# A change to a kernel

A Trainium2 kernel in raw Bass. Each change is traced through the code before it is run; then its result is given, and at the end why.

## The inputs

From the reference program:

~~~python
D_MODEL = 1024
BATCH = 1
SEQ = 256
DEPTH = 2
CHUNK = 64
N_A_LAYERS = DEPTH // 2
N_B_LAYERS = DEPTH - N_A_LAYERS
SSM_EXPAND = 2
D_INNER = SSM_EXPAND * D_MODEL
SSM_HEAD_DIM = 64
SSM_HEADS = D_INNER // SSM_HEAD_DIM
SSM_GROUPS = 8
SSM_HEADS_PER_GROUP = SSM_HEADS // SSM_GROUPS
D_STATE = 128
D_CONV = 4
CONV_DIM = D_INNER + 2 * SSM_GROUPS * D_STATE
D_IN_PROJ = 2 * D_INNER + 2 * SSM_GROUPS * D_STATE + SSM_HEADS
DT_MIN = 1e-3
DT_MAX = 1e-1
SB_HEADS = 16
SB_HEAD_DIM = D_MODEL // SB_HEADS
SB_WIDTH = SB_HEADS * SB_HEAD_DIM
Q_BLOCK = 128
D_FF = 4 * D_MODEL
DEEPNORM_ALPHA = (2 * DEPTH) ** 0.25
DEEPNORM_BETA = (8 * DEPTH) ** -0.25
LN_EPS = 1e-5
RMS_EPS = 1e-5
DEPTH_2 = 1
H_A = 8
HD_A = 64
W_A = H_A * HD_A
MOBA_BLOCK = 256
MOBA_TOPK = 3
Q_CHUNK = 64
NUM_BUCKETS = 32
MAX_EXACT = NUM_BUCKETS // 2
MAX_DISTANCE = 128
H_B = 4
HD_B = 128
W_B = H_B * HD_B
CONV_K = 4
DN_CHUNK = 64
N_GROUPS = 4
EXPERTS_PER_GROUP = 8
TOPK_IN_GROUP = 2
D_FF_EXPERT = 256
def setup_inputs(seed=0):
    out = dict(first_inputs(seed))
    for name, value in second_inputs(seed + 1).items():
        if name != "x":
            out[name + "_2"] = value
    return out
def setup_inputs(seed=0):
    import zlib
    import numpy as np
    out = dict(_drawn_inputs(seed))
    spreads = {}
    factors = {'ssm_conv_b': 3.473,
     'rel_bias_2': 3.225,
     'final_norm_w_2': 7.716,
     'norm1_w_2': 8.0,
     'norm2_w_2': 5.204,
     'b_mod_2': 3.135,
     'onorm_w_2': 8.0,
     'b_rg_2': 8.0,
     'b_re_2': 45.626}
    for name, (base, spread) in spreads.items():
        noise = np.random.default_rng([zlib.crc32(name.encode()), seed]).standard_normal(out[name].shape)
        drawn = base * np.exp(spread * noise) if base else spread * noise
        out[name] = jnp.asarray(drawn.astype(out[name].dtype))
    for name, factor in factors.items():
        out[name] = (out[name] * factor).astype(out[name].dtype)
    return out
~~~

## The kernel

This version passes the check below. Parts that the changes do not touch are left out, as marked.

~~~python
from contextlib import ExitStack
import concourse.bass as bass
from concourse import mybir
F32 = mybir.dt.float32
F32R = mybir.dt.float32r
ACT = mybir.ActivationFunctionType
ALU = mybir.AluOpType
AX_X = mybir.AxisListType.X
P = 128
T = 256
TT = T // P
D = 1024
KD = D // P
# ... lines 14 to 17 left out
NEG = -1e30
D_INNER = 2048
# ... lines 20 to 28 left out
RING = 4
# ... lines 30 to 38 left out
CONST = {}
# ... lines 40 to 44 left out
CONST_W = _n
# ... lines 46 to 50 left out
COLS_W = _n
ROWS = {}
# ... lines 53 to 57 left out
ROWS_W = _n
SMALL_W = 76
# ... lines 60 to 75 left out
def build(nc, x, weights, small, consts, levels, onehot, cols, rows, ln_rows, rms_rows, b_mod, rel_bias, out):
    with ExitStack() as ctx:
        def at(name, kib, shape, dt=F32):
            return nc.alloc_sbuf_tensor_at(name, shape, dt, offset=16512 + int(kib * 1024))
# ... lines 80 to 82 left out
        PS = ctx.enter_context(nc.psum_tensor("banks", [P, 8, 512], F32))
# ... lines 84 to 90 left out
        const = at("const", 120, [P, CONST_W])
        col = at("col", 124.25, [P, COLS_W])
        row = at("row", 125.25, [P, ROWS_W])
# ... lines 94 to 97 left out
        triu_ones = const[:, slice(*CONST["triu_ones"])]
        triu, ones = triu_ones[:, 0:128], triu_ones[:, 128:256]
        mask_neg = const[:, slice(*CONST["mask_neg"])]
        later = const[:, slice(*CONST["later"])]
        before = const[:, slice(*CONST["before"])]
        rank = const[:, slice(*CONST["rank"])]
        cc = {n: col[:, a:b] for n, (a, b) in COLS.items()}
        rr = {n: row[:, a:b] for n, (a, b) in ROWS.items()}
# ... lines 106 to 111 left out
        sx, st, su, sv = tiny[:, 128:192], tiny[:, 192:256], tiny[:, 256:320], tiny[:, 320:384]
        sw = at("softplus_ln", 202.75, [P, 64])[:, :]
        dt_all = at("dt", 202.25, [P, 64])[:, :]
        da_all = at("da", 202.5, [P, 64])[:, :]
        small_raw = at("w_small", 188, [P, KD * SMALL_W])
        small_hi = at("w_small_hi", 203, [P, KD * SMALL_W], F32R)
        small_lo = at("w_small_lo", 205.375, [P, KD * SMALL_W], F32R)
        wsh = small_hi[:, :].rearrange("p (k n) -> p k n", k=KD)
        wsl = small_lo[:, :].rearrange("p (k n) -> p k n", k=KD)
        xbcT = at("xbcT", 136, [P, 32, T])
        zT = at("zT", 168, [P, XT_TILES, T])
# ... lines 123 to 128 stand in the diff
        ysq = [at(f"y_sq{b}", 116 + 2 * b, [P, 2, T]) for b in range(2)]
# ... lines 130 to 215 left out
        S = Signals()
        raw_ready = [S[f"raw_ready{j}"] for j in range(RING)]
        def bank(n, m=1):
# ... lines 219 to 221 left out
        block = ctx.enter_context(nc.Block())
# ... lines 223 to 234 stand in the diff
                             ).then_inc(raw_ready[j], 16)
            with sp.Fori(1, UNITS // RING) as q:
                for j in range(RING):
                    load(q, j)
            for j in range(UNITS % RING):
                load(UNITS // RING, j)
            for t in range(TT):
                sp.wait_ge(S["fin_ready"], t + 1)
                sp.dma_start(out[t * P:(t + 1) * P, :], fin[:, t, :]).then_inc(S["out_done"], 16)
            sp.wait_ge(S["out_done"], 16 * TT)
        @block.scalar
        def _(act):
            A = act.activation
            step = Steps(act, S["act_step"])
            def split(q, j):
                if isinstance(q, int) and 4 * q + j >= UNITS:
                    return
                act.wait_ge(raw_ready[j], 16 * q + 16)
                wait(act, S["unit_done"], 4 * q + j - 3)
                A(hi[j][:, :], raw[j][:, :], ACT.Copy).then_inc(S["w_hi_done"], 1)
            def to_T(r, banks=4):
                for n in range(4):
                    act.wait_ge(S["tr_done"], 4 * r + n + 1)
                    A(hTh[:, 4 * (n % 2):4 * (n % 2) + 4, n // 2 * P:(n // 2 + 1) * P],
                      tr_bank(n, banks + n), ACT.Copy).then_inc(S["tr_hi"], 1)
            def softplus(n, ready, before=0):
                act.wait_ge(S[ready[0]], ready[1])
                step(A(st[:, 0:n], sx[:, 0:n], ACT.Abs))
# ... lines 263 to 278 stand in the diff
                for c in range(2):
# ... lines 280 to 284 left out
                split(i + 1, j)
                act.wait_ge(S["conv_done"], 4 * i + j + 1)
                A(xbcT[:, bass.ds(8 * i + 2 * j, 2), :], acc[j % 2][:, :, :], ACT.Silu).then_inc(S["silu_done"], 1)
            with act.Fori(0, 4) as i:
# ... lines 289 to 300 stand in the diff
                A(ysq[g % 2][:, :, :], zT[:, 2 * g:2 * g + 2, :], ACT.Square).then_inc(S["sq_done"], 1)
            def y_high(g):
                for c in range(2):
                    act.wait_ge(S["yn_done"], 2 * g + c + 1)
                    A(yTh[:, c, g, :], zT[:, 2 * g + c, :], ACT.Copy).then_inc(S["yhi"], 1)
            for hp in range(PAIRS):
                g = hp // 2
                if hp % 2 == 0:
                    act.wait_ge(S["cb_mm"], g + 1)
                    wait(act, S["m_ready"], 2 * g - 2)
                    A(cbs[g % 2][:, :], PS[:, g % 2, 0:384], ACT.Copy).then_inc(S["cb_read"], 1)
                act.wait_ge(S["d_read"], hp + 1)
                A(dec[hp % 3][:, :, :], dec[hp % 3][:, :, :], ACT.Exp).then_inc(S["exp_done"], 1)
# ... lines 314 to 363 left out
            for n in range(8):
# ... lines 365 to 367 left out
                A(dst[:, 2 * (n % 4):2 * (n % 4) + 2, :], PS[:, n % 4, :].rearrange("p (c t) -> p c t", c=2),
                  ACT.Copy, scale=scale).then_inc(S["kq_read"], 1)
                split(q + 1, j)
            for c in range(2):
# ... lines 372 to 375 left out
                for t in range(TT):
                    A(V[:, t, 512 * c:512 * c + 512], PS[:, 4 + 2 * c + t, :], ACT.Copy).then_inc(S["v_read"], 1)
                split(q + 1, j)
            def o_high(p):
                act.wait_ge(S["sb_o"], p + 1)
                A(oTh[:, p, :], PS[:, 6 + p % 2, 0:T], ACT.Copy).then_inc(S["oT_hi_done"], 1)
            for p in range(SB_PAIRS):
# ... lines 383 to 389 left out
                if p >= 1:
                    act.wait_ge(S["sb_lw"], p)
                    A(wbuf[(p - 1) % 2][:, :, :], wbuf[(p - 1) % 2][:, :, :], ACT.Exp).then_inc(S["sb_w"], 1)
# ... lines 393 to 395 left out
            A(wbuf[1][:, :, :], wbuf[1][:, :, :], ACT.Exp).then_inc(S["sb_w"], 1)
# ... lines 397 to 400 left out
            to_T(3, 0)
# ... lines 402 to 412 left out
                    A(pre[:, t, :], h[:, t, :], ACT.Square, accum_out=ms8[:, t:t + 1]).then_inc(S["rms_sq"], 1)
# ... lines 414 to 423 stand in the diff
                A((qaT, kaT)[n // 2][:, 2 * (n % 2):2 * (n % 2) + 2, :],
                  PS[:, n, :].rearrange("p (c t) -> p c t", c=2), ACT.Copy, scale=(0.125, 1.0)[n // 2]
                  ).then_inc(S["qk_read"], 1)
                split(q + 1, j)
# ... lines 428 to 430 left out
            for t in range(TT):
                A(va[:, t, :], PS[:, 4 + t, :], ACT.Copy).then_inc(S["v_read"], 1)
            split(q + 1, j)
            for n in range(6):
                q, j = unit(FIRST["conv2"], n)
                act.wait_ge(S["unit_done"], 4 * q + j + 1)
                for c in range(2):
                    w = cc["conv2_w"][:, 4 * (2 * n + c) + 3:4 * (2 * n + c) + 4]
                    A(acc2[n % 2][:, c, :], PS[:, n % 4, c * T:(c + 1) * T], ACT.Copy, scale=w
# ... lines 440 to 458 left out
            def probT(n):
                act.wait_ge(S["s_tr"], n + 1)
                wait(act, S["s_o"], n - 1)
                A(pTb[n % 2][:, :], PS[:, 2 + n % 2, 0:384], ACT.Copy).then_inc(S["s_pT"], 1)
            def ya_high(p):
                act.wait_ge(S["s_o"], 2 * p + 2)
                A(yaTh[:, p, :], PS[:, 4 + p % 2, 0:T], ACT.Copy).then_inc(S["ya_hi"], 1)
            for n in range(H_A):
                act.wait_ge(S["s_max"], n + 1)
                wait(act, S["s_tr"], n - 1)
                for c, (a, b) in enumerate(((0, P), (P, 384))):
                    A(prob[n % 2][:, a:b], PS[:, n % 2, a:b], ACT.Exp, bias=nmx[:, 2 * n + c:2 * n + c + 1],
# ... lines 471 to 475 left out
            probT(H_A - 1)
# ... lines 477 to 483 stand in the diff
                d = LT[:, 4 * t:4 * t + 4, :]
                A(d, d, ACT.Exp).then_inc(S["dec_exp"], 1)
            for t in range(TT):
                act.wait_ge(S["n_tr"], t + 1)
                A(NT[:, 4 * t:4 * t + 4, :], tr_bank(0, 6 + t), ACT.Copy).then_inc(S["n_read"], 1)
            for m in range(1, 7):
                for t in range(TT):
# ... lines 491 to 493 left out
                    A(Ub[:, 4 * t:4 * t + 4, :], tr_bank(0, t), ACT.Copy).then_inc(S["u_read"], 1)
            for n, dst, b in ((1, vn0, 6), (2, S1, 7), (3, R, 2)):
                act.wait_ge(S["vn_mm"], n)
                A(dst[:, :, :], tr_bank(0, b), ACT.Copy).then_inc(S["vn_sb"], 1)
            for t in range(TT):
                act.wait_ge(S["o_mm"], t + 1)
                A(ob[:, t, :], PS[:, 3 + t, :], ACT.Copy).then_inc(S["o_part"], 1)
            for t in range(TT):
                act.wait_ge(S["yb_tr"], t + 1)
                A(ybTh[:, :, t * P:(t + 1) * P], tr_bank(0, 5 + t), ACT.Copy).then_inc(S["yb_hi"], 1)
# ... lines 504 to 514 left out
            A(rsc[:, 10:12], rsc[:, 10:12], ACT.Exp).then_inc(S["small_act"], 1)
            b = FIRST["moe"]
            def moe(nt):
# ... lines 518 to 526 left out
                def group_high(g):
                    for c in range(2):
                        act.wait_ge(S["tr_done"], 28 + 2 * g + c + 1)
                        A(hgh[:, 4 * c:4 * c + 4, :], tr_bank(0, 7), ACT.Copy).then_inc(S["tr_hi"], 1)
# ... lines 531 to 534 left out
                def group(g):
                    for n in range(8):
# ... lines 537 to 545 left out
                        if n >= 1:
                            q, s = unit(b, 3 * n + 1, g, 24)
                            split(q + 1, s)
# ... lines 549 to 552 left out
                    split(q + 1, s)
                if nt == 1:
                    for n in range(2):
                        act.wait_ge(S["sct_mm"], n + 1)
                        A(scatter[:, 2 * n:2 * n + 2, :], PS[:, 5 + n, :].rearrange("p (g t) -> p g t", g=2), ACT.Copy
# ... lines 558 to 560 left out
                with act.Fori(1, 3) as g:
                    group(g)
# ... lines 563 to 569 stand in the diff
            with act.Else():
                moe(2)
            rms(2)
        @block.tensor
        def _(pe):
# ... lines 575 to 597 left out
            def to_T(r, source, ready, value, banks=4, per=1):
                for n in range(4):
                    t, k = n // 2, 4 * (n % 2)
                    if k == 0:
                        pe.wait_ge(S[ready], value + per * t)
                    for c in range(4):
                        last = pe.transpose(tr_bank(n, banks + n)[:, c, :], source[:, t, (k + c) * P:(k + c + 1) * P],
                                            ident)
                    last.then_inc(S["tr_done"], 1)
                pe.wait_ge(S["tr_lo"], 4 * r + 4)
# ... lines 608 to 623 stand in the diff
                in_unit(0, j)
            with pe.Fori(1, 5) as i:
# ... lines 626 to 631 stand in the diff
            da = da_all.rearrange("p (t n) -> p t n", t=TT)
# ... lines 633 to 639 stand in the diff
                wait(pe, S["x_read"], n - 3)
                t, k = n // 4, 4 * (n % 4)
                for c in range(4):
                    last = pe.transpose(tr_bank(n, 4 + n % 4)[:, c, :], xbcT[:, k + c, t * P:(t + 1) * P], ident)
# ... lines 644 to 649 stand in the diff
                mm(PS[:, g % 2, 0:256], b[:, 0:P], c, start=True, stop=True)
                mm(PS[:, g % 2, 256:384], b[:, P:T], c[:, P:T], start=True, stop=True).then_inc(S["cb_mm"], 1)
# ... lines 652 to 660 stand in the diff
                wait(pe, S["y_read"], hp - 1)
# ... lines 662 to 793 left out
            to_T(3, h, "h_ready", 5, 0)
# ... lines 795 to 797 left out
            to_T(4, hn, "hn_ready", 1)
            pe.wait_ge(S["mod_read"], 8)
            small_product([PS[:, 6, 0:8], PS[:, 6, 8:16]], 32, 8).then_inc(S["small_mm"], 1)
            pe.wait_ge(S["tab_in"], 32)
            pe.wait_ge(S["pool_init"], 1 + 1)
            mm(PS[0:H_A, 7, 0:TABLE_W], relb[:, :], tabs[:, 0:TABLE_W], start=True, stop=True
               ).then_inc(S["small_mm"], 1)
# ... lines 805 to 807 left out
                unit_N(*unit(FIRST["va"], n), hT, 4 * n, 4, [[PS[:, 4 + t, :] for t in range(TT)]], n == 0, n == 1)
# ... lines 809 to 815 stand in the diff
            for n in range(8):
# ... lines 817 to 861 left out
            last.then_inc(S["small_mm"], 1)
            pe.wait_ge(S["g_done"], 1)
            pe.wait_ge(S["ya_lo"], 4)
            for t in range(TT):
                last = mm(PS[:, 1, 4 * t:4 * t + 4], triu, gdec[:, 4 * t:4 * t + 4], start=True, stop=True)
            last.then_inc(S["small_mm"], 1)
            for t in range(TT):
                for n in range(H_B):
                    last = mm(PS[:, 4 + t, n * P:(n + 1) * P], gdec[:, 4 * t + n:4 * t + n + 1].to_broadcast([P, P]),
# ... lines 871 to 877 stand in the diff
                    last = mm(PS[:, b, (n % 2) * T + t * P:(n % 2) * T + (t + 1) * P],
                              l2r[:, 2 * n + t:2 * n + t + 1].to_broadcast([P, P]), ident, start=True, stop=True)
# ... lines 880 to 951 left out
            small_product([PS[:, 0, 0:36], PS[:, 0, 64:100]], 40, 36).then_inc(S["small_mm"], 1)
# ... lines 953 to 958 left out
            mm(PS[:, 2, 8:12], ones, oh[:, 1, :], start=False, stop=True).then_inc(S["small_mm"], 1)
            b = FIRST["moe"]
            def moe(nt):
# ... lines 962 to 1023 left out
                if nt == 1:
# ... lines 1025 to 1029 left out
                    last.then_inc(S["small_mm"], 1)
                    for g in range(4):
                        for t in range(TT):
                            o = (g % 2) * T + t * P
                            last = pe.transpose(PS[:, 5 + g // 2, o:o + P], gather[:, g, t, :], ident)
# ... lines 1035 to 1041 stand in the diff
                    group(g)
# ... lines 1043 to 1049 stand in the diff
            with pe.Else():
                moe(2)
        @block.vector
        def _(dve):
            tt, ts, stt = dve.tensor_tensor, dve.tensor_scalar, dve.scalar_tensor_tensor
            step = Steps(dve, S["dve_step"])
            def split(q, j):
                if isinstance(q, int) and 4 * q + j >= UNITS:
                    return
                dve.wait_ge(S["w_hi_done"], 4 * q + j + 1)
                tt(lo[j][:, :], raw[j][:, :], hi[j][:, :].bitcast(F32), ALU.subtract).then_inc(S["w_lo_done"], 1)
            def to_T(r, banks=4):
                for n in range(4):
                    dve.wait_ge(S["tr_hi"], 4 * r + n + 1)
                    a = (slice(None), slice(4 * (n % 2), 4 * (n % 2) + 4), slice(n // 2 * P, (n // 2 + 1) * P))
                    tt(hTl[a], tr_bank(n, banks + n), hTh[a].bitcast(F32), ALU.subtract).then_inc(S["tr_lo"], 1)
            def softplus(out, n, s, before=0):
                dve.wait_ge(s, before + 1)
                step(ts(su[:, 0:n], st[:, 0:n], 1.0, None, ALU.add))
                step(ts(sv[:, 0:n], su[:, 0:n], -1.0, None, ALU.add))
                step(tt(sv[:, 0:n], st[:, 0:n], sv[:, 0:n], ALU.subtract))
                step(dve.reciprocal(su[:, 0:n], su[:, 0:n]))
                step(tt(sv[:, 0:n], sv[:, 0:n], su[:, 0:n], ALU.mult))
# ... lines 1073 to 1094 stand in the diff
                    for c in range(2):
                        ct = 8 * i + 2 * j + c
                        for b in range(1, 4):
                            a = acc[j % 2][:, c, b:T]
                            last = stt(a, PS[:, j, c * T:(c + 1) * T - b], cc["conv_w"][:, bass.ds(4 * ct + 3 - b, 1)],
                                       a, ALU.mult, ALU.add)
                            if not (c == 1 and b == 3):
                                last.then_inc(S["conv_tap"], 1)
# ... lines 1103 to 1113 stand in the diff
                tt(X[:, t, k * P:(k + 4) * P].rearrange("p (n d) -> p n d", d=64),
                   PS[:, 4 + n % 4, :].rearrange("p (n d) -> p n d", d=64),
                   dt_all[:, 32 * t + 2 * k:32 * t + 2 * k + 8].rearrange("p (n o) -> p n o", o=1
                                                                         ).to_broadcast([P, 8, 64]),
                   ALU.mult).then_inc(S["x_read"], 1)
            def decay_arg(hp):
                dve.wait_ge(S["csb_done"], hp + 1)
                wait(dve, S["y_done"], hp - 2)
                for c in range(2):
                    n, o = 2 * hp + c, PS[:, 2 + hp % 2, c * T:(c + 1) * T]
                    stt(dec[hp % 3][:, c, 0:T], o, ncs[:, n:n + 1], mask_neg, ALU.add, ALU.add)
                    last = stt(dec[hp % 3][:, c, T:T + P], o[:, P:T], ncs[:, 32 + n:33 + n], mask_neg[:, 0:P],
                               ALU.add, ALU.add)
                last.then_inc(S["d_read"], 1)
            def skip(hp):
                dve.wait_ge(S["y_done"], hp + 1)
                wait(dve, S["yg_done"], hp - 1)
                stt(ysk[hp % 2][:, :], xbcT[:, hp, :], cc["skip"][:, hp:hp + 1], PS[:, 4 + hp % 2, 0:T], ALU.mult,
                    ALU.add).then_inc(S["y_read"], 1)
# ... lines 1133 to 1171 left out
            def layer_norm(r, last_unit, banks):
                dve.wait_ge(S["unit_done"], last_unit)
                for t in range(TT):
# ... lines 1175 to 1179 left out
                    ts(veps[:, t:t + 1], mv[:, t, 1:2], LN_EPS, None, ALU.add).then_inc(S["ln_var"], 1)
# ... lines 1181 to 1188 left out
            def mlp(m, first):
# ... lines 1190 to 1192 left out
                def low(j, n):
                    dve.wait_ge(S["act_hi"], j + 1)
                    tt(aTl[n % 2][:, :, :], sbuf[n % 2][:, :].rearrange("p (c t) -> p c t", c=2),
                       aTh[n % 2][:, :, :].bitcast(F32), ALU.subtract).then_inc(S["act_lo"], 1)
# ... lines 1197 to 1214 left out
            def mod_read(k, bank):
                dve.wait_ge(S["mod_in"], 16)
                dve.wait_ge(S["unit_done"], FIRST[f"mod{k}"] + 4)
                for c in range(2):
                    a = mod[:, k, 512 * c:512 * c + 512]
                    tt(a, a, PS[:, bank + c, :], ALU.add).then_inc(S["mod_read"], 1)
# ... lines 1221 to 1234 left out
            for p in range(SB_PAIRS + 1):
                if p < SB_PAIRS:
# ... lines 1237 to 1239 left out
                    stt(n[:, :, :], z, 0.0, abuf[p % 2][:, :, :], ALU.max, ALU.add).then_inc(S["sb_nlo"], 1)
                    dve.wait_ge(S["sb_nlo"], p + 1)
                    wait(dve, S["sb_o"], p - 1)
                    tt(wbuf[p % 2][:, :, :], z, n[:, :, :], ALU.subtract).then_inc(S["sb_zl"], 1)
                if p >= 1:
                    dve.wait_ge(S["sb_after"], p)
                    w = wbuf[(p - 1) % 2][:, :, :]
                    tt(w, w, PS[:, 4:6, 0:384], ALU.subtract).then_inc(S["sb_lw"], 1)
# ... lines 1248 to 1262 left out
            def rms(r):
                for t in range(TT):
                    dve.wait_ge(S["rms_sq"], TT * r + t + 1)
                    ts(veps[:, t:t + 1], ms8[:, t:t + 1], 1.0 / D, EPS2, ALU.mult, ALU.add).then_inc(S["ln_var"], 1)
                for t in range(TT):
                    dve.wait_ge(S["ln_rstd"], 8 + TT * r + t + 1)
                    if r < 2:
                        stt(hn[:, t, :], h[:, t, :], rstd[:, t:t + 1], mod[:, 3 * r + 1, :], ALU.mult, ALU.mult
                            ).then_inc(S["rms_t"], 1)
                    else:
                        dve.wait_ge(S["final_in"], 16)
                        stt(fin[:, t, :], h[:, t, :], rstd[:, t:t + 1], final_row[:, :], ALU.mult, ALU.mult
                            ).then_inc(S["fin_ready"], 1)
            rms(0)
            to_T(4)
# ... lines 1278 to 1284 stand in the diff
            softplus(gdec, 8, S["dt_exp"], 2)
            stt(gdec.rearrange("p (t n) -> p t n", t=TT), gdec.rearrange("p (t n) -> p t n", t=TT), -1.0,
                rr["a_log2"].rearrange("p (o n) -> p o n", o=1).to_broadcast([P, TT, 4]), ALU.mult, ALU.mult
                ).then_inc(S["g_done"], 1)
            dve.wait_ge(S["small_mm"], 3 + 1)
# ... lines 1290 to 1292 left out
            for n in range(6):
                q, j = unit(FIRST["conv2"], n)
                dve.wait_ge(S["conv_first"], 32 + 2 * n + 2)
                for c in range(2):
                    for b in range(1, 4):
                        k = 4 * (2 * n + c) + 3 - b
                        a = acc2[n % 2][:, c, b:T]
                        last = stt(a, PS[:, n % 4, c * T:(c + 1) * T - b], cc["conv2_w"][:, k:k + 1], a, ALU.mult,
# ... lines 1301 to 1331 left out
            def per(v, n=P):
                return v.rearrange("p (n o) -> p n o", o=1).to_broadcast([P, v.shape[1], n])
            dve.wait_ge(S["small_mm"], 4 + 1)
# ... lines 1335 to 1341 stand in the diff
                    m = 4 * t + n
                    last = stt(LT[:, m, :], tr_bank(0, 4 + t)[:, n, :], ncum[:, m:m + 1], mask_neg[:, 0:P], ALU.add,
                               ALU.add)
# ... lines 1345 to 1348 left out
            for n in range(4):
                dve.wait_ge(S["l2_bc"], n + 1)
                a = qkvT[:, 2 * n:2 * n + 2, :]
                stt(a, a, 128.0 ** -0.5 if n < 2 else 1.0, PS[:, n, :].rearrange("p (c t) -> p c t", c=2), ALU.mult,
# ... lines 1353 to 1364 left out
            tt(R[:, :, :], tr_bank(0, 6), per(beta[:, 0:4]), ALU.mult).then_inc(S["vk_read"], 1)
# ... lines 1366 to 1376 left out
            for t in range(TT):
# ... lines 1378 to 1382 left out
                tt(Xi[:, b, :], wide(ident), Xi[:, b, :], ALU.subtract).then_inc(S["x_upd"], 1)
            for m in range(1, 7):
                for t in range(TT):
# ... lines 1386 to 1389 left out
                    tt(XiT[:, b, :], XiT[:, b, :], tr_bank(0, 4 + t), ALU.subtract).then_inc(S["x_upd"], 1)
# ... lines 1391 to 1394 left out
            tt(R[:, :, :], R[:, :, :], per(beta[:, 4:8]), ALU.mult).then_inc(S["r1_done"], 1)
# ... lines 1396 to 1405 left out
            ts(rs8, rs8, 1.0 / P, EPS2, ALU.mult, ALU.add).then_inc(S["o_stat"], 1)
# ... lines 1407 to 1434 left out
            to_T(6, 0)
            mod_read(5, 4)
            def over(v, n):
                return v.rearrange("p (t o) -> p t o", o=1).to_broadcast([P, TT, n])
            def first_best(dst, v, best, tmp, n):
                step(tt(dst, v, over(best, n), ALU.is_equal))
                step(tt(dst, dst, rank[:, 0:n].rearrange("p (o n) -> p o n", o=1).to_broadcast([P, TT, n]), ALU.mult))
                step(dve.reduce_max(tmp, dst, axis=AX_X))
                step(tt(dst, dst, over(tmp, n), ALU.is_equal))
            dve.wait_ge(S["small_mm"], 6 + 1)
# ... lines 1445 to 1451 stand in the diff
            first_best(oh_g, lg[:, :, 0:4], rsc[:, 0:2], rsc[:, 6:8], 4)
            for t in range(TT):
                g4 = oh_g[:, t, :].rearrange("p (g o) -> p g o", o=1).to_broadcast([P, 4, 8])
# ... lines 1455 to 1459 left out
            step(stt(leg, oh1, NEG, leg, ALU.mult, ALU.add))
            step(dve.reduce_max(rsc[:, 10:12], leg, axis=AX_X))
            first_best(oh2, leg, rsc[:, 10:12], rsc[:, 6:8], 8)
            tt(rsc[:, 10:12], rsc[:, 10:12], rsc[:, 8:10], ALU.subtract).then_inc(S["rt_max"], 1)
            dve.wait_ge(S["small_act"], 2 + 3)
            step(ts(rsc[:, 12:14], rsc[:, 10:12], 1.0, None, ALU.add))
# ... lines 1466 to 1470 left out
            step(tt(oh1, oh1, oh2, ALU.add))
            for t in range(TT):
                g4 = oh_g[:, t, :].rearrange("p (g o) -> p g o", o=1).to_broadcast([P, 4, 8])
                e4 = oh1[:, t, :].rearrange("p (o e) -> p o e", o=1).to_broadcast([P, 4, 8])
                last = tt(comb[:, t, :].rearrange("p (g e) -> p g e", g=4), g4, e4, ALU.mult)
            last.then_inc(S["rt_done"], 1)
            dve.wait_ge(S["small_mm"], 7 + 1)
# ... lines 1478 to 1484 stand in the diff
                    dve.wait_ge(S["act_hi"], 32 + e + 1)
                    tt(eTl[n % 2][:, :, 0:nt * P], PS[:, 2, 0:2 * nt * P].rearrange("p (c t) -> p c t", c=2),
                       eTh[n % 2][:, :, 0:nt * P].bitcast(F32), ALU.subtract).then_inc(S["act_lo"], 1)
                def gated(e, n):
                    for t in range(nt):
# ... lines 1490 to 1493 left out
                        stt(ubuf[n % 2][:, s], PS[:, n % 2 if nt == 1 else t, 256:512], w, gbuf[n % 2][:, s],
                            ALU.mult, ALU.mult).then_inc(S["gu_done"], 1)
                def group_low(g):
                    for c in range(2):
                        dve.wait_ge(S["tr_hi"], 28 + 2 * g + c + 1)
                        tt(hgl[:, 4 * c:4 * c + 4, :], tr_bank(0, 7), hgh[:, 4 * c:4 * c + 4, :].bitcast(F32),
                           ALU.subtract).then_inc(S["tr_lo"], 1)
                def add_group(g):
                    for t in range(TT):
                        dve.wait_ge(S["sc_mm"], 2 * g + t + 1)
                        a = h[:, t, :].rearrange("p (c n) -> p c n", c=2)
                        tt(a, a, PS[:, 5:7, :], ALU.add).then_inc(S["sc_read"], 1)
                def group(g):
                    for n in range(8):
# ... lines 1508 to 1511 left out
                        split(q + 1, s)
                        gated(e, n)
                        q, s = unit(b, max(3 * n, 1), g, 24)
                        split(q + 1, s)
                        if n == 0 and nt == 1 and not (isinstance(g, int) and g == 0):
                            add_group(g - 1)
                        if n >= 1:
                            q, s = unit(b, 3 * n + 1, g, 24)
                            split(q + 1, s)
# ... lines 1521 to 1524 left out
                    if nt == 1:
                        dve.wait_ge(S["unit_done"], 4 * q + s + 1)
# ... lines 1527 to 1534 stand in the diff
                            last = ts(gather[:, g, t, :], slots[:, :], place[:, n:n + 1], route[:, 0, t, g:g + 1],
                                      ALU.is_equal, ALU.mult)
# ... lines 1537 to 1543 stand in the diff
                    group(g)
                group(3)
# ... lines 1546 to 1549 left out
                else:
                    dve.wait_ge(S["unit_done"], UNITS)
                    for t in range(TT):
# ... lines 1553 to 1555 left out
                        tt(h[:, t, :], h[:, t, :], pre[:, t, :], ALU.add).then_inc(S["moe_done"], 1)
# ... lines 1557 to 1567 left out
        def _(pool):
            pool.memset(mhalf, -0.5).then_inc(S["pool_init"], 1)
            pool.wait_ge(S["pool_init"], 1)
# ... lines 1571 to 1591 left out
            def layer_norm(r, free):
                pool.wait_ge(*free)
                pool.dma_start(ln_row[:, :, :].rearrange("p a d -> p (a d)"),
                               ln_rows[r:r + 1, :].to_broadcast([P, 2 * D])).then_inc(S["row_in"], 16)
# ... lines 1596 to 1603 left out
                for t in range(TT):
                    pool.wait_ge(S["ln_gain"], TT * r + t + 1)
                    pool.tensor_tensor(h[:, t, :], pre[:, t, :], ln_row[:, 1, :], ALU.add).then_inc(S["h_ready"], 1)
# ... lines 1607 to 1622 left out
            pool.dma_start(rms_row[0][:, :], rms_rows[:, 0:D].to_broadcast([P, D])).then_inc(S["rms_rows_in"], 16)
# ... lines 1624 to 1635 left out
            pool.memset(relb[32:33, :], 1.0).then_inc(S["pool_init"], 1)
            pool.wait_ge(S["pool_init"], 1 + 1)
# ... lines 1638 to 1650 left out
            pool.dma_start(rms_row[1][:, :], rms_rows[:, D:2 * D].to_broadcast([P, D])).then_inc(S["rms_rows_in"], 16)
            pool.wait_ge(S["l2_ms"], 1)
            pool.tensor_tensor(l2r, l2r, mhalf[:, 0:1].to_broadcast([P, 16]), ALU.pow).then_inc(S["l2_rstd"], 1)
# ... lines 1654 to 1671 left out
            for t in range(TT):
                pool.wait_ge(S["up_part"], t + 1)
                pool.tensor_tensor(mm_a[:, t, :], mm_a[:, t, :], gate_b[:, t, :], ALU.add).then_inc(S["mix_ready"], 1)
            def residual(r):
                for t in range(TT):
                    pool.wait_ge(S["res_t"], TT * r + t + 1)
                    pool.tensor_tensor(h[:, t, :], h[:, t, :], pre[:, t, :], ALU.add).then_inc(S["res_done"], 1)
# ... lines 1679 to 1681 left out
            pool.iota(slots[:, :], pattern=[[1, P]], base=0, channel_multiplier=0,
                      allow_small_or_imprecise_dtypes=True).then_inc(S["pool_init"], 1)
            pool.dma_start(final_row[:, :], rms_rows[:, 2 * D:3 * D].to_broadcast([P, D])).then_inc(S["final_in"], 16)
            pool.wait_ge(S["pool_init"], 2 + 1)
# ... lines 1686 to 1688 left out
def _pack(np, inputs):
# ... lines 1690 to 1736 left out
    small = np.concatenate([w_in[:, 3 * D_INNER:], w2[:, 3584:3592], inputs["w_rg_2"][0], inputs["w_re_2"][0]], 1)
    cols = np.concatenate([
# ... lines 1739 to 1744 left out
    rows = np.concatenate([inputs[n].reshape(-1) for n in
# ... lines 1746 to 1752 left out
def _constants(np):
    i, j = np.arange(P)[:, None], np.arange(P)[None, :]
    consts = np.concatenate([i == j, i + j == P - 1, i <= j, i >= 0 * j, np.where(i <= j, 0.0, NEG),
# ... lines 1756 to 1780 left out
~~~

## The check

Each version is built for the chip and then run in the instruction-level simulator with its race detector on. The run must end, and the outputs must be finite and agree with the reference within bounds. A version can fail by a data race, a semaphore race, a deadlock, NaN or inf, wrong values, a read of memory that it has not written, or a refusal by the build. The simulator fills memory that was never written with NaN and refuses most reads of bytes that still belong to an earlier tile.

## Change 1, to the kernel above

~~~diff
--- before.py
+++ after.py
@@ -123,6 +123,9 @@
         X = at("X", 184, [P, TT, D_INNER])
         yTh = at("yT_hi", 152, [P, 2, GROUPS, T], F32R)
         yTl = at("yT_lo", 136, [P, XT_TILES, T], F32R)
+        csT_hi = at("sums_hi", 128, [32, T], F32R)
+        csT_lo = at("sums_lo", 129, [32, T], F32R)
+        pick = at("pick", 130, [32, 32], F32R)
         acc = [at(f"conv{b}", 184 + 2 * b, [P, 2, T]) for b in range(2)]
         dec = [at(f"decay{b}", 104 + 3 * b, [P, 2, 384]) for b in range(3)]
         cbs = [at(f"cb{b}", 113 + 1.5 * b, [P, 384]) for b in range(2)]
@@ -223,12 +226,13 @@
         @block.sync
         def _(sp):
             sp.dma_start(h[:, :, :], x.rearrange("(t p) d -> p t d", p=P)).then_inc(S["x_in"], 16)
-            sp.dma_start(const[:, :], consts).then_inc(S["const_in"], 16)
-            sp.dma_start(small_raw[:, :], small).then_inc(S["const_in"], 16)
-            sp.dma_start(col[:, :], cols).then_inc(S["const_in"], 16)
-            sp.dma_start(row[:, :], rows.to_broadcast([P, ROWS_W])).then_inc(S["const_in"], 16)
+            sp.dma_start(const[:, :], consts).then_inc(S["x_in"], 16)
             for j in range(RING):
                 sp.dma_start(raw[j][:, :], weights[j]).then_inc(raw_ready[j], 16)
+                if j == 0:
+                    sp.dma_start(col[:, :], cols).then_inc(S["const_in"], 16)
+            sp.dma_start(small_raw[:, :], small).then_inc(S["const_in"], 16)
+            sp.dma_start(row[:, :], rows.to_broadcast([P, ROWS_W])).then_inc(S["const_in"], 16)
             def load(q, j):
                 sp.wait_ge(S["w_lo_done"], 4 * q + j - 3)
                 sp.dma_start(raw[j][:, :], weights[bass.ds(4 * q + j, 1), :, :].rearrange("o p n -> (o p) n")
@@ -263,16 +267,15 @@
                 A(st[:, 0:n], st[:, 0:n], ACT.Exp, scale=-1.0).then_inc(S[ready[2]], 1)
                 act.wait_ge(S[ready[2]], before + 1)
                 A(sw[:, 0:n], st[:, 0:n], ACT.Ln, bias=1.0).then_inc(S[ready[2]], 1)
-            act.wait_ge(S["const_in"], 64)
-            A(small_hi[:, :], small_raw[:, :], ACT.Copy).then_inc(S["small_hi_done"], 1)
+            to_T(0)
             for j in range(RING):
                 split(0, j)
-            to_T(0)
+            act.wait_ge(S["const_in"], 48)
+            A(small_hi[:, :], small_raw[:, :], ACT.Copy).then_inc(S["small_hi_done"], 1)
+            A(pick[:, :], const[0:32, 0:32], ACT.Copy).then_inc(S["small_hi_done"], 1)
             A(cc["c"], cc["c"], ACT.Silu).then_inc(S["c_ready"], 1)
             act.wait_ge(S["c_ready"], 1)
             A(c_hi[:, :], cc["c"], ACT.Copy).then_inc(S["c_ready"], 1)
-            step(A(rr["a_log"], rr["a_log"], ACT.Exp))
-            softplus(64, ("dt_read", 1, "dt_exp"))
             def conv(i, j, q):
                 u0 = FIRST["in"] + j
                 act.wait_ge(S["unit_done"], 4 * i + j + 1)
@@ -289,12 +292,17 @@
                 for j in range(RING):
                     conv(i, j, None)
             for i in range(4, 6):
+                if i == 5:
+                    step(A(rr["a_log"], rr["a_log"], ACT.Exp))
+                    softplus(64, ("dt_read", 1, "dt_exp"))
                 for j in range(RING):
                     n = 4 * i + j - 16
                     act.wait_ge(S["unit_done"], 4 * i + j + 1)
                     A(zT[:, 2 * n:2 * n + 2, :], PS[:, j, :].rearrange("p (c t) -> p c t", c=2), ACT.Silu
                       ).then_inc(S["z_done"], 1)
                     split(i + 1, j)
+            act.wait_ge(S["small_mm"], 1 + 1)
+            A(csT_hi[:, :], PS[0:32, 6, 0:T], ACT.Copy).then_inc(S["csT_done"], 1)
             def y_square(g):
                 act.wait_ge(S["yg_done"], 2 * g + 2)
                 wait(act, S["ms_done"], g - 1)
@@ -414,10 +422,10 @@
             rms(0)
             to_T(4)
             plain_splits(FIRST["mod3"], 4)
-            act.wait_ge(S["small_read"], 1 + 1)
+            act.wait_ge(S["small_read"], 2 + 1)
             A(beta.rearrange("p (t n) -> p t n", t=TT), bg[:, :, 0:4], ACT.Sigmoid).then_inc(S["small_act"], 1)
             step(A(rr["a_log2"], rr["a_log2"], ACT.Exp))
-            softplus(8, ("small_read", 3, "dt_exp"), 2)
+            softplus(8, ("small_read", 4, "dt_exp"), 2)
             for n in range(4):
                 q, j = unit(FIRST["qa"], n)
                 act.wait_ge(S["unit_done"], 4 * q + j + 1)
@@ -477,7 +485,7 @@
             ya_high(3)
             for n in range(4):
                 A(rn[:, 2 * n:2 * n + 2, :], qkvT[:, 2 * n:2 * n + 2, :], ACT.Square).then_inc(S["l2_sq"], 1)
-            act.wait_ge(S["small_read"], 3 + 1)
+            act.wait_ge(S["small_read"], 4 + 1)
             A(ecum, ncum, ACT.Exp, scale=-1.0).then_inc(S["small_act"], 1)
             for t in range(TT):
                 act.wait_ge(S["dec_arg"], t + 1)
@@ -563,7 +571,7 @@
                 group(3)
                 if nt == 1:
                     scatter_now(3)
-            act.wait_ge(S["small_read"], 5 + 1)
+            act.wait_ge(S["small_read"], 6 + 1)
             crowd = act.value_load(most[0:1, 0:1], min_val=0, max_val=T)
             with act.If(crowd <= CROWD):
                 moe(1)
@@ -608,16 +616,13 @@
             def tiles(*parts):
                 return [lambda k, s=s: s[:, k, :] for s in parts]
             hT = tiles(hTh, hTl)
-            pe.wait_ge(S["const_in"], 64)
-            to_T(0, h, "x_in", 16, per=0)
+            to_T(0, h, "x_in", 32, per=0)
             def small_product(outs, c0, n):
                 for t in range(TT):
                     for k in range(KD):
                         last = product(outs[t], [f(k)[:, t * P:(t + 1) * P] for f in hT],
                                        [s[:, k, c0:c0 + n] for s in (wsh, wsl)], k == 0, k == KD - 1)
                 return last
-            pe.wait_ge(S["small_lo_done"], 1)
-            small_product([PS[:, 4, 0:32], PS[:, 4, 32:64]], 0, 32).then_inc(S["small_mm"], 1)
             def in_unit(q, j):
                 unit_T(q, j, hT, [PS[:, j, c * T:(c + 1) * T] for c in range(2)])
             for j in range(RING):
@@ -626,6 +631,8 @@
                 for j in range(RING):
                     pe.wait_ge(S["conv_done"], 4 * i + j - 3)
                     in_unit(i, j)
+            pe.wait_ge(S["small_lo_done"], 1)
+            small_product([PS[:, 4, 0:32], PS[:, 4, 32:64]], 0, 32).then_inc(S["small_mm"], 1)
             for j in range(RING):
                 pe.wait_ge(S["z_done"], j + 1)
                 in_unit(5, j)
@@ -633,7 +640,9 @@
             pe.wait_ge(S["da_done"], 1)
             mm(PS[:, 5, 0:32], triu, da[:, 0, :], start=True, stop=True)
             mm(PS[:, 5, 32:64], ones, da[:, 0, :], start=True, stop=False)
-            mm(PS[:, 5, 32:64], triu, da[:, 1, :], start=False, stop=True).then_inc(S["small_mm"], 1)
+            mm(PS[:, 5, 32:64], triu, da[:, 1, :], start=False, stop=True)
+            mm(PS[0:32, 6, 0:T], da[:, 0, :], triu_ones, start=True, stop=False)
+            mm(PS[0:32, 6, P:T], da[:, 1, :], triu, start=False, stop=True).then_inc(S["small_mm"], 1)
             pe.wait_ge(S["small_read"], 1)
             pe.wait_ge(S["silu_done"], 16)
             for n in range(8):
@@ -644,6 +653,7 @@
                 last.then_inc(S["xtr_done"], 1)
             pe.wait_ge(S["x_read"], 8)
             pe.wait_ge(S["z_done"], 8)
+            pe.wait_ge(S["small_read"], 2)
             def scores(g):
                 wait(pe, S["cb_read"], g - 1)
                 b, c = xbcT[:, 16 + g, :], xbcT[:, 24 + g, :]
@@ -652,9 +662,9 @@
             def running(hp):
                 wait(pe, S["d_read"], hp - 1)
                 for c in range(2):
-                    o, n = PS[:, 2 + hp % 2, c * T:(c + 1) * T], 2 * hp + c
-                    mm(o, da[:, 0, n:n + 1].to_broadcast([P, P]), triu_ones, start=True, stop=False)
-                    last = mm(o[:, P:T], da[:, 1, n:n + 1].to_broadcast([P, P]), triu, start=False, stop=True)
+                    o, one = PS[:, 2 + hp % 2, c * T:(c + 1) * T], pick[:, 2 * hp + c:2 * hp + c + 1].to_broadcast([32, P])
+                    mm(o, one, csT_hi[:, :], start=True, stop=False)
+                    last = mm(o, one, csT_lo[:, :], start=False, stop=True)
                 last.then_inc(S["csb_done"], 1)
             def head_y(hp):
                 pe.wait_ge(S["m_ready"], hp + 1)
@@ -809,7 +819,7 @@
             for n in range(6):
                 pe.wait_ge(*(S["qk_read"], n + 1) if n < 4 else (S["conv_done"], 16 + n - 3))
                 unit_T(*unit(FIRST["conv2"], n), hT, [PS[:, n % 4, c * T:(c + 1) * T] for c in range(2)])
-            pe.wait_ge(S["small_read"], 1 + 1)
+            pe.wait_ge(S["small_read"], 2 + 1)
             pe.wait_ge(S["tab_sb"], 1)
             for n in range(2):
                 unit_N(*unit(FIRST["zb"], n), hT, 4 * n, 4, [[PS[:, 6 + t, :] for t in range(TT)]], n == 0, n == 1)
@@ -871,7 +881,7 @@
                               triu, start=True, stop=True)
                 last.then_inc(S["gb_mm"], 1)
             pe.wait_ge(S["l2_rstd"], 1)
-            pe.wait_ge(S["small_read"], 3 + 1)
+            pe.wait_ge(S["small_read"], 4 + 1)
             for n in range(8):
                 b = (0, 1, 2, 3)[n // 2]
                 for t in range(TT):
@@ -1035,7 +1045,7 @@
                         if g % 2:
                             last.then_inc(S["sct_mm"], 1)
                     gather_group(0)
-                    pe.wait_ge(S["small_read"], 6 + 1)
+                    pe.wait_ge(S["small_read"], 7 + 1)
                     pe.wait_ge(S["sct_sb"], 2)
                 group(0)
                 with pe.Fori(1, 3) as g:
@@ -1043,7 +1053,7 @@
                 group(3)
                 if nt == 1:
                     scatter_group(3)
-            pe.wait_ge(S["small_read"], 5 + 1)
+            pe.wait_ge(S["small_read"], 6 + 1)
             crowd = pe.value_load(most[0:1, 0:1], min_val=0, max_val=T)
             with pe.If(crowd <= CROWD):
                 moe(1)
@@ -1073,22 +1083,14 @@
                 dve.wait_ge(s, before + 2)
                 step(tt(sv[:, 0:n], sv[:, 0:n], sw[:, 0:n], ALU.add))
                 step(stt(out, sx[:, 0:n], 0.0, sv[:, 0:n], ALU.max, ALU.add))
-            dve.wait_ge(S["small_hi_done"], 1)
+            to_T(0)
+            for j in range(RING):
+                split(0, j)
+            dve.wait_ge(S["small_hi_done"], 2)
             tt(small_lo[:, :], small_raw[:, :], small_hi[:, :].bitcast(F32), ALU.subtract
                ).then_inc(S["small_lo_done"], 1)
-            for j in range(RING):
-                split(0, j)
-            to_T(0)
             dve.wait_ge(S["c_ready"], 2)
             tt(c_lo[:, :], cc["c"], c_hi[:, :].bitcast(F32), ALU.subtract).then_inc(S["c_ready"], 1)
-            dve.wait_ge(S["small_mm"], 1)
-            tt(sx.rearrange("p (t n) -> p t n", t=TT), PS[:, 4, 0:64].rearrange("p (t n) -> p t n", t=TT),
-               rr["dt_bias"].rearrange("p (o n) -> p o n", o=1).to_broadcast([P, TT, 32]), ALU.add
-               ).then_inc(S["dt_read"], 1)
-            softplus(dt_all, 64, S["dt_exp"])
-            stt(da_all.rearrange("p (t n) -> p t n", t=TT), dt_all.rearrange("p (t n) -> p t n", t=TT), -1.0,
-                rr["a_log"].rearrange("p (o n) -> p o n", o=1).to_broadcast([P, TT, 32]), ALU.mult, ALU.mult
-                ).then_inc(S["da_done"], 1)
             with dve.Fori(0, 4) as i:
                 for j in range(RING):
                     dve.wait_ge(S["conv_first"], 8 * i + 2 * j + 2)
@@ -1103,11 +1105,22 @@
                                 dve.wait_ge(S["conv_tap"], 20 * i + 5 * j + 3 * c + b)
                     last.then_inc(S["conv_done"], 1)
                     split(i + 1, j)
-            for i in range(4, 6):
-                for j in range(RING):
-                    split(i + 1, j)
+            for j in range(RING):
+                split(5, j)
+            dve.wait_ge(S["small_mm"], 1)
+            tt(sx.rearrange("p (t n) -> p t n", t=TT), PS[:, 4, 0:64].rearrange("p (t n) -> p t n", t=TT),
+               rr["dt_bias"].rearrange("p (o n) -> p o n", o=1).to_broadcast([P, TT, 32]), ALU.add
+               ).then_inc(S["dt_read"], 1)
+            softplus(dt_all, 64, S["dt_exp"])
+            stt(da_all.rearrange("p (t n) -> p t n", t=TT), dt_all.rearrange("p (t n) -> p t n", t=TT), -1.0,
+                rr["a_log"].rearrange("p (o n) -> p o n", o=1).to_broadcast([P, TT, 32]), ALU.mult, ALU.mult
+                ).then_inc(S["da_done"], 1)
+            for j in range(RING):
+                split(6, j)
             dve.wait_ge(S["small_mm"], 1 + 1)
             ts(ncs, PS[:, 5, 0:64], -1.0, None, ALU.mult).then_inc(S["small_read"], 1)
+            dve.wait_ge(S["csT_done"], 1)
+            tt(csT_lo[:, :], PS[0:32, 6, 0:T], csT_hi[:, :].bitcast(F32), ALU.subtract).then_inc(S["small_read"], 1)
             for n in range(8):
                 t, k = n // 4, 4 * (n % 4)
                 dve.wait_ge(S["xtr_done"], n + 1)
@@ -1278,7 +1291,7 @@
             mod_read(3, 0)
             dve.wait_ge(S["small_mm"], 2 + 1)
             dve.tensor_copy(bg, PS[:, 6, 0:16].rearrange("p (t n) -> p t n", t=TT)).then_inc(S["small_read"], 1)
-            dve.wait_ge(S["small_read"], 1 + 1)
+            dve.wait_ge(S["small_read"], 2 + 1)
             tt(sx[:, 0:8].rearrange("p (t n) -> p t n", t=TT), bg[:, :, 4:8],
                rr["dt_bias2"].rearrange("p (o n) -> p o n", o=1).to_broadcast([P, TT, 4]), ALU.add
                ).then_inc(S["small_read"], 1)
@@ -1335,7 +1348,7 @@
             ts(l2r, PS[:, 0, 0:16], EPS2, None, ALU.add).then_inc(S["l2_ms"], 1)
             dve.wait_ge(S["small_mm"], 5 + 1)
             ts(ncum, PS[:, 1, 0:8], -1.0, None, ALU.mult).then_inc(S["small_read"], 1)
-            dve.wait_ge(S["small_read"], 3 + 1)
+            dve.wait_ge(S["small_read"], 4 + 1)
             for t in range(TT):
                 dve.wait_ge(S["gb_mm"], t + 1)
                 for n in range(H_B):
@@ -1445,7 +1458,7 @@
             tt(lg[:, :, :], PS[:, 0, 0:128].rearrange("p (t n) -> p t n", t=TT)[:, :, 0:36],
                rr["b_route"].rearrange("p (o n) -> p o n", o=1).to_broadcast([P, TT, 36]), ALU.add
                ).then_inc(S["small_read"], 1)
-            dve.wait_ge(S["small_read"], 4 + 1)
+            dve.wait_ge(S["small_read"], 5 + 1)
             step(dve.reduce_max(rsc[:, 0:2], lg[:, :, 0:4], axis=AX_X))
             ts(rsc[:, 2:4], rsc[:, 0:2], -1.0, None, ALU.mult).then_inc(S["rt_max"], 1)
             oh_g, leg, oh1, oh2 = route[:, 0, :, 0:4], route[:, 2, :, :], route[:, 3, :, :], route[:, 4, :, :]
@@ -1478,7 +1491,7 @@
             step(dve.tensor_copy(place[:, 0:12], PS[:, 2, 0:12]))
             step(dve.reduce_max(place[:, 12:13], place[:, 8:12], axis=AX_X))
             dve.tensor_copy(most[:, :], place[:, 12:13]).then_inc(S["small_read"], 1)
-            dve.wait_ge(S["small_read"], 5 + 1)
+            dve.wait_ge(S["small_read"], 6 + 1)
             b = FIRST["moe"]
             def moe(nt):
                 def low(e, n):
@@ -1527,8 +1540,8 @@
                         tt(yg[:, :].rearrange("p (c n) -> p c n", c=2), PS[:, 3:5, :],
                            mod[:, 5, :].rearrange("p (c n) -> p c n", c=2), ALU.mult).then_inc(S["yg_sb"], 1)
                     split(q + 1, s)
+                dve.wait_ge(S["pool_init"], 2 + 1)
                 if nt == 1:
-                    dve.wait_ge(S["pool_init"], 2 + 1)
                     for g in range(4):
                         for t in range(TT):
                             n = 4 * t + g
@@ -1537,7 +1550,7 @@
                     last.then_inc(S["gather_ready"], 1)
                     dve.wait_ge(S["small_mm"], 8 + 1)
                     dve.tensor_copy(slot_comb[:, :], PS[:, 2, 0:32]).then_inc(S["small_read"], 1)
-                    dve.wait_ge(S["small_read"], 6 + 1)
+                    dve.wait_ge(S["small_read"], 7 + 1)
                     group_low(0)
                 group(0)
                 with dve.Fori(1, 3) as g:
~~~

### Trace

1. The hunks, in order.
- Tiles: `csT_hi` (128 KiB), `csT_lo` (129), `pick` (130), all on 32 partitions.
- Sync: `const` moves to `x_in` (total 32); `col`, `small_raw` and `row` remain on `const_in` (total 48), issued among the first weight loads.
- ACT start: `to_T(0)`, the splits, then `small_hi` and `pick` with two `small_hi_done` increments.
- ACT z loop: `a_log` Exp and softplus move to i == 5; afterwards `csT_hi` is copied from bank 6 and `csT_done` is raised.
- ACT, PE and DVE: later `small_read` thresholds go up by one.
- PE: `x_in` 32; the dt product moves behind the loop over units 1 to 4; two matmuls write `PS[0:32, 6, ...]`; a `small_read` 2 wait stands before `scores`; `running` uses `pick` and `csT`.
- DVE: reordered start, dt block moved between split 5 and split 6, `csT_lo` from bank 6, and the `pool_init` wait leaves its `if`.

2. Tiles. `csT_hi` takes 256 × 4 = 1024 bytes (128 to 129 KiB), `csT_lo` 129 to 130, `pick` 128 bytes at 130. Of the printed tiles, `ysq` ends at 120, `row` starts at 125.25 and `xbcT` starts at 136. The width of `row` and other owners of 128 to 136 are in left-out lines, so nothing is concluded there.

3. Loads. Does any early reader lose its wait? PE takes `ident` after `to_T(0, h, "x_in", 32, per=0)`, and 32 is reached only when both DMAs are complete. ACT's `const[0:32, 0:32]` read follows `tr_done`, which PE raises after that wait; the first 128 columns are `i == j`, so `pick` is an identity. `col` and `row` are covered on ACT by `const_in` 48, which is 3 × 16. DVE reads `conv_w` only after `small_hi_done` 2, which ACT raises after that wait. All printed readers are covered.

4. Start order. PE transposes into banks 4 to 7, ACT and DVE answer with `tr_hi` and `tr_lo`, and PE waits for `tr_lo` 4. Splits follow on both engines, needing only `raw_ready`. No engine waits there on the `small` work, so there is no cycle.

5. The moved dt block. Could it deadlock? PE runs units 1 to 4, the last needing `conv_done` 13 to 16, then waits for `small_lo_done` 1, raised before DVE's conv loop. The product goes to bank 4, while units use banks 0 to 3.
DVE does split(5, j), needing `w_hi_done` 21 to 24 from ACT's i = 4 trip, which needs `unit_done` 17 to 20. Those come from PE before the product. DVE then waits for `small_mm` 1, raises `dt_read`, and ACT at i = 5 runs softplus without needing unit 5. `da_done` comes before split(6, j), while `unit_done` 21 to 24 rests on split 5, already done. The chain advances.

6. The sums. The first matmul gives, for head n, triu sums in columns 0 to 127 and the full sum of tile 0 in columns 128 to 255; the second, with `start=False`, adds tile 1's triu sums in columns 128 to 255, where the bits are set. That equals what `running` formed before. `pick` column 2·hp + c broadcast to [32, 128] selects that row on every output partition, and hi plus lo are added. For hp = 0, c = 1 it is column 1; for the last pair, 15, column 31. Shapes agree.

7. Bank 6 afterwards. Who else writes it, and after which wait? PE's order is:
`mm(PS[0:32, 6, P:T], ..., stop=True).then_inc(S["small_mm"], 1)`
`pe.wait_ge(S["small_read"], 1)`
`pe.wait_ge(S["silu_done"], 16)`
then for n in 0..7: `wait(pe, S["x_read"], n - 3)` and transposes into `tr_bank(n, 4 + n % 4)`. DVE reads the results from `PS[:, 4 + n % 4, :]`, so n = 0, 1, 2, 3 use banks 4, 5, 6, 7.
At n = 2 the `x_read` threshold is -1, so nothing is waited for, and PE overwrites bank 6.

8. Do the waits in front of it cover the readers? The first `small_read` increment is `ts(ncs, PS[:, 5, 0:64], ...)`, a read of bank 5. Bank 6 is read by ACT, `A(csT_hi[:, :], PS[0:32, 6, 0:T], ACT.Copy)`, after `small_mm` 2, and by DVE, `tt(csT_lo[:, :], PS[0:32, 6, 0:T], ...)`, which raises `small_read` to 2. DVE issues that read after `ncs` and after `csT_done`. The value 1 therefore says nothing about either bank 6 read.
`silu_done` 16 comes from the conv trips, before the z loop on ACT, so it does not cover the copy either. The `small_read` 2 wait is placed after all eight transposes, before `scores`. `x_read` first matters at n = 4, two transposes too late. The PE lines from `da_done` through the transposes are all printed, so no unseen wait intervenes.

9. Real schedule. After `ncs`, PE needs only two groups of four transposes to reach bank 6, while DVE must wait for `csT_done` and then read. ACT may still be finishing the `csT_hi` copy. Write and reads share bank 6, quadrant 0, and the transposes also destroy the sums. The Trainium skill (PSUM) says the hardware does not arbitrate between engines on one bank × quadrant, raising a collision with wrong data.

10. Renumbering. `small_read` increments run: ncs 1, csT_lo 2, bg 3, sx 4, ncum 5, logits 6, most 7, slot_comb 8. The waits printed are 3, 4, 5, 6, 7 and 8 at the matching places. The `pool_init` wait for 3 is raised by Pool without dependence on the branch. These close.

11. Weighing. The new reads of bank 6 have no edge to PE's n = 2 transposes on any schedule, so the race detector should report a PSUM conflict before any comparison of values. Wrong values could follow from the same spot but rank behind it. No deadlock or refusal was found in the printed lines. The forecast is a data race.

Verdict before the run: it fails with a data race (chance of passing: 4 in 100).

### Result

The version failed with a data race.

~~~text
PsumBankConflict: PSUM bank conflict (core 0): PE WRITE(banks) and the earlier Activation READ(banks) both use PSUM bank 6, partitions 0-31, and nothing orders them: the earlier instruction is Activation instruction #97 and engine PE is only synchronized with Activation instructions through #96.
Prior Instruction I-535 : ACT Activation wait:S[small_mm]>=2 out=[dt.float32r@sums_hi_80_set:[[256, 32], [1, 256]]] in=[dt.float32@banks_set+3072:[[4096, 32], [1, 256]], 0, 1, 0] func=ActivationFunctionType.Copy  update:S[csT_done]++1
Current Instruction I-3210 :  PE Matmult out=[dt.float32@banks_set+3072:[[4096, 128], [1, 128]]] in=[dt.float32@const_64_set:[[1032, 128], [1, 128]], dt.float32@xbcT_75_set+2048:[[8192, 128], [1, 128]]] start_tensor_calc=True stop_tensor_calc=True is_transpose=True tile_size=(128, 128) tile_position=(0, 0) 
~~~

## Trying a fix

Step 8 found this fault: I-535 is ACT's `csT_hi` copy out of bank 6, and I-3210 is PE's n = 2 transpose into it. `small_read` 1 covers only `ncs`; PE needs 2, which follows `csT_done` and `csT_lo`, so both bank 6 readers.

~~~diff
--- before.py
+++ after.py
@@ -644,5 +644,5 @@
             mm(PS[0:32, 6, 0:T], da[:, 0, :], triu_ones, start=True, stop=False)
             mm(PS[0:32, 6, P:T], da[:, 1, :], triu, start=False, stop=True).then_inc(S["small_mm"], 1)
-            pe.wait_ge(S["small_read"], 1)
+            pe.wait_ge(S["small_read"], 2)
             pe.wait_ge(S["silu_done"], 16)
             for n in range(8):
~~~

DVE raises `small_read` to 2 after `csT_done`, so PE's transposes follow both bank 6 reads, and `ncs` on bank 5. No cycle arises: ACT's copy and DVE's subtraction need only unit 5 and `small_mm` 2, which PE issues earlier. The later wait for 2 becomes redundant. No counts change. Remaining risks are left-out owners of 128 to 131 KiB and left-out waits on `x_in` or `const_in`; passing is likely. Chance of passing: 85 in 100.

The patched version passed the check.

The pass shows that no race, deadlock or wrong value was left for this check; the patched version was not run on a chip. The patch cures the fault. It gives up the overlap of the n = 0 and n = 1 transposes, into banks 4 and 5, with the two bank 6 reads; a wait for 2 just before n = 2 would keep it, untested. The try names too few needs of the two reads: they also stand behind `split(6, j)` on ACT and DVE and the loads it waits for, and DVE's read waits for `csT_done`. None of these needs the transposes, so there is still no cycle.

## Why change 1 failed

The deciding rule, that two engines on one bank and quadrant need an order, comes from the message and the Trainium skill (PSUM), by which collisions return wrong data. Before the change nothing was kept in bank 6 there, so a wait covering `ncs` on bank 5 was enough. By the code, a transpose that came before a read would also overwrite the sums. Nothing else orders the two on a chip, so the harm can occur there; the failed version was not run on one.

The trace in hindsight. The forecast was right, and steps 7 and 8 decided it. The message confirms the ACT read; the DVE read, also named in step 8, is not in the message, though the code leaves it equally unordered.

Step 4 is wrong on one point: DVE's splits do not need only `raw_ready`, they wait for `w_hi_done`, which ACT's splits raise; its conclusion that there is no cycle still holds.

Step 2 left the space from 128 to 136 KiB open because of left-out lines. Step 9 guessed at timing, which the finding did not need. The patched version keeps the three tiles, so its pass ends the doubt of step 2, for this check only.

To carry over. When a change gives a PSUM bank new readers, find the next access to that bank and quadrant by another engine, and check that the waits in front of it cover every new reader, directly or through a chain. A value that an earlier read of another bank raises does not cover them.
